# A change to a kernel

A Trainium2 kernel in Tile. Each change is traced through the code before it is run; then its result is given, and at the end why.

## The inputs

From the reference program:

~~~python
D_MODEL = 1024
BATCH = 1
SEQ = 512
DEPTH = 1
DEC_BATCH = 1
DEC_SEQ = 32
PAST_LEN = 256
CHUNK = 64
HEAD_DIM = 64
A_HEADS = D_MODEL // HEAD_DIM
A_KV_HEADS = A_HEADS // 4
A_GROUP = A_HEADS // A_KV_HEADS
A_WINDOW = 128
A_PREV = A_WINDOW // CHUNK
B_HEADS = D_MODEL // HEAD_DIM
B_PREV = 8
B_REACH = B_PREV * CHUNK
REL_CLIP = 128
N_REL = 2 * REL_CLIP + 1
D_FF = 2816
CONV_W = 3
EPS = 1e-6
NEG_INF = -1e30
A_Q = A_HEADS * HEAD_DIM
A_KV = A_KV_HEADS * HEAD_DIM
B_W = B_HEADS * HEAD_DIM
N_IN = A_Q + 2 * A_KV + 3 * B_W + 2 * D_MODEL
SPLITS = (A_Q, A_Q + A_KV, A_Q + 2 * A_KV, A_Q + 2 * A_KV + B_W,
          A_Q + 2 * A_KV + 2 * B_W, A_Q + 2 * A_KV + 3 * B_W,
          A_Q + 2 * A_KV + 3 * B_W + D_MODEL)
kernel_name = 'hybrid_swa_sink_chunkband_convffn_step'
_drawn_inputs = setup_inputs
def setup_inputs(seed: int = 0) -> dict:
    key = jax.random.key(seed)
    ks = jax.random.split(key, 22)
    nrm = lambda k, shape, scale: scale * jax.random.normal(k, shape, jnp.float32)
    wa, wb = min(A_WINDOW, PAST_LEN), min(B_REACH, PAST_LEN)
    return {
        'x_prompt': nrm(ks[0], (BATCH, SEQ, D_MODEL), 1.0),
        'x_sample': nrm(ks[1], (DEC_BATCH, DEC_SEQ, D_MODEL), 1.0),
        'cache_a_k': nrm(ks[2], (DEPTH, DEC_BATCH, wa, A_KV_HEADS, HEAD_DIM), 1.0),
        'cache_a_v': nrm(ks[3], (DEPTH, DEC_BATCH, wa, A_KV_HEADS, HEAD_DIM), 1.0),
        'cache_b_k': nrm(ks[4], (DEPTH, DEC_BATCH, wb, B_HEADS, HEAD_DIM), 1.0),
        'cache_b_v': nrm(ks[5], (DEPTH, DEC_BATCH, wb, B_HEADS, HEAD_DIM), 1.0),
        'cache_ffn_conv': nrm(ks[6], (DEPTH, DEC_BATCH, CONV_W - 1, 2 * D_FF), 1.0),
        'norm1_g': 1.0 + nrm(ks[7], (DEPTH, D_MODEL), 0.02),
        'w_in': nrm(ks[8], (DEPTH, D_MODEL, N_IN), D_MODEL ** -0.5),
        'b_gate': nrm(ks[9], (DEPTH, 2 * D_MODEL), 0.02),
        'qn_a_g': 1.0 + nrm(ks[10], (DEPTH, HEAD_DIM), 0.02),
        'kn_a_g': 1.0 + nrm(ks[11], (DEPTH, HEAD_DIM), 0.02),
        'qn_b_g': 1.0 + nrm(ks[12], (DEPTH, HEAD_DIM), 0.02),
        'kn_b_g': 1.0 + nrm(ks[13], (DEPTH, HEAD_DIM), 0.02),
        'sinks_a': nrm(ks[14], (DEPTH, A_HEADS), 0.5),
        'rel_bias_b': nrm(ks[15], (DEPTH, N_REL, B_HEADS), 0.1),
        'w_out': nrm(ks[16], (DEPTH, D_MODEL, D_MODEL), D_MODEL ** -0.5),
        'norm2_g': 1.0 + nrm(ks[17], (DEPTH, D_MODEL), 0.02),
        'w_up': nrm(ks[18], (DEPTH, D_MODEL, 2 * D_FF), D_MODEL ** -0.5),
        'conv_w': nrm(ks[19], (DEPTH, CONV_W, 2 * D_FF), CONV_W ** -0.5),
        'conv_b': nrm(ks[20], (DEPTH, 2 * D_FF), 0.02),
        'w_down': nrm(ks[21], (DEPTH, D_FF, D_MODEL), D_FF ** -0.5),
    }
def setup_inputs(seed=0):
    import zlib
    import numpy as np
    out = dict(_drawn_inputs(seed))
    spreads = {}
    factors = {'norm1_g': 2.822,
     'b_gate': 8.0,
     'qn_a_g': 8.0,
     'kn_a_g': 2.754,
     'qn_b_g': 8.0,
     'kn_b_g': 2.8,
     'sinks_a': 34.472,
     'rel_bias_b': 8.0,
     'norm2_g': 2.814,
     'conv_b': 3.672,
     'cache_a_v': 7.834}
    for name, (base, spread) in spreads.items():
        noise = np.random.default_rng([zlib.crc32(name.encode()), seed]).standard_normal(out[name].shape)
        drawn = base * np.exp(spread * noise) if base else spread * noise
        out[name] = __import__('jax').numpy.asarray(drawn.astype(out[name].dtype))
    for name, factor in factors.items():
        out[name] = (out[name] * factor).astype(out[name].dtype)
    return out
~~~

## The kernel

This version passes the check below. Parts that the changes do not touch are left out, as marked.

~~~python
import heapq
from contextlib import ExitStack, nullcontext
import numpy as np
import concourse.bass as bass
import concourse.tile as tile
from concourse import mybir
F32 = mybir.dt.float32
F32R = mybir.dt.float32r
AF = mybir.ActivationFunctionType
ALU = mybir.AluOpType
PSUM = bass.MemoryType.PSUM
D = 1024
NP = 512
NS = 32
T = NP + NS
HALVES = ((0, 272), (272, 272))
KC = D // 128
HEADS = 16
KV = 4
CA = 128
CB = 256
FF = 2816
UT = 2 * FF // 128
GT = FF // 128
PAIRS = 8
REST = GT - 2 * PAIRS
EARLY = 5
UNITS = PAIRS // 2
H = T // 2
EPS = 1e-6
NEG = -1e30
A_BLK = 80
B_BLK = 96
LN_EXP = "natural_log_exp_and_others"
QA, KA, VA, QB, KB, VB, GA, GB = 0, 8, 10, 12, 20, 28, 36, 44
_names = (("n2", 8), ("bg", 16), ("qk", 4), ("sink", 16), ("sink_s", 4),
          ("cw0", UT), ("cw1", UT), ("cw2", UT), ("cb", UT), ("cc", 2 * UT))
COL, _o = {}, 0
for _n, _w in _names:
    COL[_n] = (_o, _o + _w)
    _o += _w
NCOLS = _o
A_T = [(0, 0, 128, 128)] + [(128 + 256 * (t - 1), 128 * (t - 1), 256, 0) for t in range(1, 4)]
B_OFF = [0, 128, 384, 768]
LAT_FIRST, LAT_ROW = 9.15, 0.35
LAT_SQ, LAT_NORM, LAT_DMA = 2.9, 6.89, 3.63
LAT_Z, LAT_SOFT, LAT_PT = 6.55, 9.34, 4.75
LAT_SOFT_S, LAT_PTS = 8.46, 1.1
PACE_A, PACE_B, PACE_S = 7.09, 5.87, 1.44
WARM = 7
START = "x0a w0 x0b x1 w1 x2 w0 x3 w1 x4 x5 x6 x7"
FIRST = 3
RESCALE = 8
GATES_B = (1, 2, 12, 12)
SOONER = 300
LATER = -300
class Stream:
    def __init__(self, nc):
        self.nc = nc
        self.clock, self.seq, self.next = 0.0, 0, 0.0
        self.tasks, self.heads = [], []
        self.live = {}
    def matmul(self, out, lhsT, rhs, **kw):
        n = 1
        for d in rhs.shape[1:]:
            n *= d
        self.clock += max(n / 2350, 0.108)
        return self.nc.tensor.matmul(out, lhsT=lhsT, rhs=rhs, **kw)
    def transpose(self, out, src, ident):
        self.clock += 0.109
        return self.nc.tensor.transpose(out, src, ident)
    def run(self, gen):
        for wait in gen:
            heapq.heappush(self.tasks, (self.clock + wait, self.seq, gen))
            self.seq += 1
            break
    def queue(self, fetch, start, needs, pace, ahead=0):
        self.heads.insert(len(self.heads) - ahead, [fetch, start, needs, None, pace])
        self.prefetch()
    def reserve(self, name, n, limit):
        while self.live.get(name, 0) + n > limit:
            self.idle()
        self.live[name] = self.live.get(name, 0) + n
    def release(self, name, n):
        self.live[name] -= n
    def prefetch(self):
        for h in self.heads[:2]:
            if h[0] is not None:
                h[3] = h[0]()
                h[0] = None
    def ready(self, now):
        if not self.heads or self.clock < self.next:
            return False
        return all(n and n[0] <= now for n in self.heads[0][2])
    def step(self):
        if self.tasks and self.tasks[0][0] <= self.clock:
            self.run(heapq.heappop(self.tasks)[2])
        elif self.ready(self.clock):
            _, start, _, loaded, pace = self.heads.pop(0)
            self.next = self.clock + pace
            self.run(start(loaded))
            self.prefetch()
    def idle(self):
        before = len(self.tasks), len(self.heads), self.seq
        self.step()
        if before == (len(self.tasks), len(self.heads), self.seq):
            self.clock += 0.1
    def flush(self):
        while self.tasks or self.heads:
            self.idle()
def body(ctx, tc, a, o):
    nc = tc.nc
    pe = Stream(nc)
    mm, transpose = pe.matmul, pe.transpose
    act = nc.scalar.activation
    V, G = nc.vector, nc.gpsimd
    rr = lambda t: t.bitcast(F32)
    const = ctx.enter_context(tc.tile_pool(name="const", bufs=1))
    wp = ctx.enter_context(tc.tile_pool(name="wp", bufs=2))
    xp = ctx.enter_context(tc.tile_pool(name="xp", bufs=1))
    psd = ctx.enter_context(tc.tile_pool(name="psd", bufs=3, space=PSUM))
    psa = ctx.enter_context(tc.tile_pool(name="psa", bufs=5, space=PSUM))
    n1 = const.tile([128, 8], F32, name="n1")
    nc.scalar.preload_act_table_set(LN_EXP)
    def bank(pool):
        return pool.tile([128, 512], F32, name="ps")
    loads = {}
    def load(out, src, kind="x"):
        with tc.issue_after(loads[kind].ins) if kind in loads else nullcontext():
            loads[kind] = nc.sync.dma_start(out=out, in_=src)
    plan = []
    for u in range(13):
        for g in range(4):
            if GATES_B[g] == u:
                plan += [GB + 2 * g, GB + 2 * g + 1]
        if u < 4:
            if u % 2 == 0:
                plan += [KA + u // 2, VA + u // 2]
            plan += [QA + 2 * u, QA + 2 * u + 1, GA + 2 * u, GA + 2 * u + 1]
        elif u < 12:
            plan += [QB + u - 4, KB + u - 4, VB + u - 4]
    sources = [a["w_in"][m] for m in plan] + [a["w_out"][m] for m in range(8)]
    ffn = len(sources)
    gate_order = list(range(2 * PAIRS, GT)) + [j + e * PAIRS for j in range(PAIRS) for e in range(2)]
    for i in gate_order:
        sources += [a["w_up"][i], a["w_up"][GT + i]]
    sources += [a["w_down"][m] for m in range(KC * REST // 8)]
    W = {}
    state = {"prepped": 0, "used": 0}
    def prep(n):
        raw = wp.tile([128, 1024], F32, name="w_raw", bufs=2)
        hi = wp.tile([128, 1024], F32R, name="w_hi")
        lo = wp.tile([128, 1024], F32R, name="w_lo")
        W[n] = (hi, lo)
        cuts = (0, 256, 1024) if n < 2 else (0, 1024)
        for c in map(slice, cuts, cuts[1:]):
            load(raw[:, c], sources[n][:, c])
            if n < ffn:
                G.tensor_scalar(hi[:, c], raw[:, c], 1.0, 1.0, ALU.mult, ALU.mult)
            else:
                nc.scalar.copy(hi[:, c], raw[:, c])
            V.tensor_tensor(lo[:, c], raw[:, c], rr(hi)[:, c], ALU.subtract)
            yield
    def prep_next():
        with tc.high_priority(LATER):
            for _ in prep(state["prepped"]):
                pass
        state["prepped"] += 1
    def weights():
        n = state["used"]
        state["used"] += 1
        while state["prepped"] < min(n + 3, len(sources)):
            prep_next()
        return W.pop(n)
    def triple(ps, w, k, c0, cn, first, last):
        ks = slice(128 * k, 128 * k + 128)
        xs, xl = (x[:, c0:c0 + cn] for x in moving[k])
        mm(ps[:, :cn], lhsT=w[0][:, ks], rhs=xs, start=first, stop=False)
        mm(ps[:, :cn], lhsT=w[0][:, ks], rhs=xl, start=False, stop=False)
        mm(ps[:, :cn], lhsT=w[1][:, ks], rhs=xs, start=False, stop=last)
    assert FIRST + 2 <= RESCALE
    moving = [None] * KC
    early, norm_done, scaled = [], [], []
    def dense(evac, pool=None):
        if not norm_done:
            return dense_first(evac)
        if early:
            pool = psa
            early.clear()
        w = weights()
        for s, (c0, cn) in enumerate(HALVES):
            ps = bank(pool or psd)
            for k in range(KC):
                triple(ps, w, k, c0, cn, k == 0, k == KC - 1)
                if k == KC - 1:
                    evac(s, c0, cn, ps[:, :cn])
                if xt:
                    rescale(state["used"], s, k)
                pe.step()
    def rescale(n, s, k):
        if n == RESCALE - 1 and k % 2 == 0:
            j = 4 * s + k // 2
            with tc.issue_after(state["left"].ins):
                V.tensor_tensor(xt[j], xt[j], rstd, ALU.mult)
        half = HALVES[0] if (n, s) == (RESCALE, 1) else HALVES[1] if (n, s) == (RESCALE + 1, 0) else None
        if half:
            c = slice(half[0], half[0] + half[1])
            row_split(k, xt[k][:, c], "n1", *(t[:, c] for t in moving[k]))
            if k == KC - 1:
                scaled.append(n)
                if n > RESCALE:
                    xt.clear()
    def interleaved(halves, ks):
        for k in ks:
            for ps, w, s in halves:
                triple(ps, w, k, *HALVES[s], k == 0, k == KC - 1)
                pe.step()
# ... lines 218 to 227 left out
        for i, (ps, _, s) in enumerate(halves):
            c0, cn = HALVES[s]
            early[i // 2][0](s, c0, cn, ps[:, :cn])
    def leave(z, ps, c0, cn):
        if not scaled:
            state["left"] = V.tensor_tensor(z, ps, rstd[:, c0:c0 + cn], ALU.mult)
            return state["left"]
        return nc.scalar.copy(z, ps)
    cols = const.tile([128, NCOLS], F32, name="cols")
    def col(name, i):
        return n1[:, i:i + 1] if name == "n1" else cols[:, COL[name][0] + i:COL[name][0] + i + 1]
    ident = const.tile([128, 128], F32, name="ident")
    ones = const.tile([128, 128], F32R, name="ones")
    V.memset(rr(ones), 1.0 / D)
    bdiag = const.tile([128, 128], F32R, name="bdiag")
# ... lines 243 to 245 left out
    eps = const.tile([128, 1], F32, name="eps")
    V.memset(eps, EPS)
    gains = const.tile([128, 4], F32, name="gains")
    qk0 = COL["qk"][0]
    def newton(st, cn, pool):
        y = pool.tile([128, 272], F32, name="t_y")[:, :cn]
        act(y, st, AF.Ln, bias=eps)
        act(y, y, AF.Exp, scale=-0.5)
        b = pool.tile([128, 272], F32, name="t_b")[:, :cn]
        act(b, y, AF.Square)
        V.scalar_tensor_tensor(b, st, eps, b, ALU.add, ALU.mult)
        return b, y
    def row_split(k, x, gname, h=None, l=None):
        if h is None:
            h = xp.tile([128, T], F32R, name=f"xh{k}")
            l = xp.tile([128, T], F32R, name=f"xl{k}")
        act(h, x, AF.Identity, scale=col(gname, k))
        V.scalar_tensor_tensor(l, x, col(gname, k), rr(h), ALU.mult, ALU.subtract)
        return h, l
    class RowNorm:
        def __init__(self, slots, tmp):
            self.slots, self.tmp, self.n, self.sums = slots, tmp, 0, []
            self.r = xp.tile([128, T], F32, name="rstd")
        def row(self, x, e):
            q = self.slots.tile([128, T], F32, name="s")
# ... lines 271 to 282 left out
        def finish(self):
            yield LAT_FIRST if xt else LAT_ROW
            with tc.high_priority(SOONER):
                for c0, cn in HALVES:
                    st = bank(psa)[:, :cn]
                    mm(st, lhsT=rr(ones), rhs=self.sum[:, c0:c0 + cn], start=True, stop=True)
                    rs = self.r[:, c0:c0 + cn]
                    b, y = newton(st, cn, self.tmp)
                    V.scalar_tensor_tensor(rs, b, -3.0, y, ALU.add, ALU.mult)
                    V.tensor_scalar(rs, rs, -0.5, 1.0, ALU.mult, ALU.mult)
            norm_done.append(True)
    mix = ctx.enter_context(ExitStack())
    sp = mix.enter_context(tc.tile_pool(name="sp", bufs=19, side="right"))
    att = ctx.enter_context(ExitStack())
    ap = att.enter_context(tc.tile_pool(name="ap", bufs=2))
    slot = lambda dt=F32: sp.tile([128, T], dt, name="s")
# ... lines 299 to 301 left out
        mm(warm, lhsT=zeros[:, :128], rhs=zeros[:, :512], start=i == 0, stop=i == WARM - 1)
# ... lines 303 to 305 left out
    for step in START.split():
# ... lines 307 to 309 left out
        else:
            c = {"": slice(0, T), "a": slice(0, HALVES[0][1]), "b": slice(HALVES[0][1], T)}[step[2:]]
            load(xt[n][:, c], a["x"][n][:, c])
            if c.start == 0:
                moving[n] = [xp.tile([128, T], F32R, name=f"x{p}{n}") for p in "hl"]
# ... lines 315 to 326 left out
    def head_norm(gi, write):
        def task(s, c0, cn, ps):
            z = ap.tile([128, 272], F32, name="z", bufs=4)[:, :cn]
            sq = ap.tile([128, 272], F32, name="t_sq", bufs=2)[:, :cn]
            sqh = ap.tile([128, 272], F32R, name="t_sqh")[:, :cn]
            sql = ap.tile([128, 272], F32R, name="t_sql")[:, :cn]
# ... lines 333 to 345 left out
            zn = ap.tile([128, 272], F32, name="zn")[:, :cn]
# ... lines 347 to 349 left out
        def evac(s, c0, cn, ps):
            pe.run(task(s, c0, cn, ps))
        return evac
    def split(dst_hi, dst_lo, src, e=V):
        nc.scalar.copy(dst_hi, src)
        e.tensor_tensor(dst_lo, src, rr(dst_hi), ALU.subtract)
    def dup(t, own, other):
        nc.sync.dma_start(out=rr(t)[other], in_=rr(t)[own])
    def pair_rows():
        return ((0, slice(0, 64), slice(64, 128)), (1, slice(64, 128), slice(0, 64)))
    def load_q(stacks, sample, ready):
        def write(s, c0, cn, zn):
            n = min(cn, NP - c0)
            for hh, own, other in pair_rows():
                q = stacks[hh]
                nc.scalar.copy(q[own, c0:c0 + n], zn[own, :n])
                V.tensor_tensor(q[other, c0:c0 + n], zn[own, :n], rr(q)[own, c0:c0 + n], ALU.subtract)
            if s == 1:
                sample(zn[:, NP - c0:NP - c0 + NS])
                ready.append(pe.clock + LAT_NORM)
        return write
# ... lines 371 to 386 left out
        def evac(s, c0, cn, ps):
            leave(z[:, c0:c0 + cn], ps, c0, cn)
            if s == 1:
                pe.run(task())
        return evac
    def softmax(p, tiles, mx, sinkcol):
        n = len(tiles)
        nm = ap.tile([128, 4], F32, name="nm", bufs=3)[:, :n]
        V.tensor_scalar(nm, mx, -1.0, 1.0, ALU.mult, ALU.mult)
        sm = ap.tile([128, 4], F32, name="sm", bufs=4)[:, :n]
        for t, sl in enumerate(tiles):
            act(p[:, sl], p[:, sl], AF.Exp, bias=nm[:, t:t + 1], accum_out=sm[:, t:t + 1])
        if sinkcol is not None:
            es = ap.tile([128, 4], F32, name="es", bufs=3)[:, :n]
            act(es, nm, AF.Exp, bias=sinkcol)
            V.tensor_tensor(sm, sm, es, ALU.add)
        rc = ap.tile([128, 4], F32, name="rc", bufs=3)[:, :n]
        V.reciprocal(rc, sm)
        for t, sl in enumerate(tiles):
            G.tensor_scalar(p[:, sl], p[:, sl], rc[:, t:t + 1], 1.0, ALU.mult, ALU.mult)
    def scores(out, lhs, rhs, bias, floor, mx):
        ps = bank(psa)
        n = len(lhs)
        for i in range(n):
            mm(ps[:, :rhs[i].shape[1]], lhsT=lhs[i], rhs=rhs[i], start=i == 0, stop=i == n - 1)
        ps = ps[:, :out.shape[1]]
        V.tensor_tensor_reduce(out=out, in0=ps, in1=bias, op0=ALU.add, op1=ALU.max, scale=1.0,
                               scalar=floor, accum_out=mx)
    def transposed(p, blocks, n):
        ps = bank(psa)
        for src, dst in blocks:
            transpose(ps[:, dst:dst + 128], p[:, src:src + 128], ident)
        h = ap.tile([128, 512], F32R, name="pt_h", bufs=3)
        l = ap.tile([128, 512], F32R, name="pt_l", bufs=3)
        nc.scalar.copy(h[:, :n], ps[:, :n])
        V.tensor_tensor(l[:, :n], ps[:, :n], rr(h)[:, :n], ALU.subtract)
        return h, l
    def fold(po, dst, hh, n):
        own, other = ((slice(0, 64), slice(64, 128)), (slice(64, 128), slice(0, 64)))[hh]
        t = ap.tile([128, 512], F32, name="t_o", bufs=2)
        nc.scalar.copy(t[own, :n], po[other])
        V.tensor_tensor(dst[own], po[own], t[own, :n], ALU.add)
    def fetch(name, i, cols, src):
        t = ap.tile([128, cols], F32, name=name)
        v = t[:, :src.shape[1]]
        load(v, src, "bias")
        return v
    def attend_prompt(q, kh, kl, bias, floor, sinkcol, geo, groups, vt, hh, dst, dh, scored, done):
        p = ap.tile([128, 1280], F32, name="p")
        mx = ap.tile([128, 4], F32, name="mx", bufs=4)
        tiles = []
        for t, (pc, k0, n, bc) in enumerate(geo):
# ... lines 439 to 447 left out
        for blocks, n, _ in groups:
# ... lines 449 to 453 left out
        for (h, l), (_, _, prods) in zip(pts, groups):
# ... lines 455 to 462 left out
    def attend_sample(lhs, rhs, bias, floor, sinkcol, nb, rows, pv, dst, scored, done):
        n = nb * rows
        p = ap.tile([128, 288], F32, name="p_s", bufs=1)[:, :n]
        mx = ap.tile([128, 1], F32, name="mx_s")
# ... lines 467 to 471 left out
        ps = bank(psa)[:rows, :nb * 128]
        for b in range(nb):
            transpose(ps[:, 128 * b:128 * b + 128], p[:, rows * b:rows * b + rows], ident)
        pt = ap.tile([128, 3, 128], F32, name="pts", bufs=2)[:rows, :nb]
# ... lines 476 to 496 left out
    def after(x, y):
        tc.add_manual_dep(x.ins, y.ins.name,
                          mybir.DependencyInfo(mybir.DependencyClass.Sync, mybir.DependencyReason.DATA),
                          reason="batch")
    def gates(base, ids, done):
        zs, evs = [], []
        for i in ids:
            z = slot()
            def evac(s, c0, cn, ps, z=z):
                evs.append(leave(z[:, c0:c0 + cn], ps, c0, cn))
# ... lines 507 to 516 left out
    class Join:
        def __init__(self, n, fn):
            self.n, self.fn, self.zs = n, fn, None
        def gate(self, zs):
            self.zs = zs
            self.one()
        def one(self):
            self.n -= 1
            if self.n == 0:
                self.fn(self.zs)
    def load_ka(t):
        pe.reserve("k", 4, 8)
        pe.reserve("ks", 2, 2)
        kh = [ap.tile([128, NP], F32R, name="k", bufs=8) for _ in range(2)]
        kl = [ap.tile([128, NP], F32R, name="k", bufs=8) for _ in range(2)]
        sh = [ap.tile([128, 288], F32R, name="ks_hi")[:, :NS + CA] for _ in range(2)]
        sl = [ap.tile([128, 288], F32R, name="ks_lo")[:, :NS + CA] for _ in range(2)]
        raw = ap.tile([128, CB], F32, name="c_k", bufs=1)[:, :CA]
# ... lines 535 to 553 left out
    def load_va(t):
        pe.reserve("v", 2, 4)
        pe.reserve("vs", 2, 6)
        vt = ap.tile([128, 4, 2, 2, 64], F32R, name="v")
        vs = ap.tile([128, 3, 128], F32, name="v_s", bufs=3)[:A_BLK, :2]
        ready = []
        dense(load_v(vt, vs, a["ca_v"][t], o["va"][t], NP - CA, ready))
        return vt, vs, ready
    joins = [Join(4, None) for _ in range(KC)]
    def gates_b(g):
        def done(zs):
            for u in range(2):
                joins[2 * g + u].gate(zs[u])
        gates(8, (2 * g, 2 * g + 1), done)
    def gates_at(u):
        for g in range(4):
            if GATES_B[g] == u:
                gates_b(g)
    def group_a(j, ka, va):
        half = j % 2
        kh, kl, vt, vs = ka[0][half], ka[1][half], va[0], va[1]
        qsam = ap.tile([128, 4, NS], F32R, name="q_sa")
        oa = [slot() for _ in range(2)]
        def join(gz):
            for u in range(2):
                G.tensor_tensor(gz[u], gz[u], oa[u], ALU.mult)
                gate_part[2 * j + u] = gz[u]
        both = Join(6, join)
# ... lines 582 to 584 left out
        def scored():
            pe.release("q", 1)
            kuse.one()
        def finished():
            vuse.one()
            both.one()
        def finished_s():
            pe.release("vs", 1)
            both.one()
        for u in range(2):
            pe.reserve("q", 2, 5)
            st2 = [ap.tile([128, NP], F32R, name="q", bufs=5) for _ in range(2)]
            ready = []
            qready.append(ready)
            def sample(zn, u=u):
                for hh, own, other in pair_rows():
                    h = 2 * u + hh
                    nc.scalar.copy(qsam[own, h], zn[own])
                    V.tensor_tensor(qsam[other, h], zn[own], rr(qsam)[own, h], ALU.subtract)
            for hh in range(2):
                h = 4 * j + 2 * u + hh
                def start(bias, u=u, hh=hh, st2=st2, h=h):
                    sc = col("sink", h)
                    return attend_prompt(st2[hh], kh, kl, bias, sc, sc, a_geo, a_groups, vt, half,
                                         oa[u], hh, scored, finished)
                pe.queue(lambda h=h: fetch("bias", h, 512, a["alibi"][h]), start, (ready, ka[2], va[2]), PACE_A)
            dense(head_norm(0, load_q(st2, sample, ready)))
        def pv(po, pt):
            for hh, own, _ in pair_rows():
                for b in range(2):
                    mm(po[own], lhsT=vs[:, b, 64 * half:64 * half + 64],
                       rhs=pt[:, b].rearrange("p (u h q) -> p u h q", u=2, h=2)[:, :, hh, :],
                       start=b == 0, stop=b == 1, skip_group_check=True)
# ... lines 618 to 630 left out
    qs_hi = [const.tile([128, 128], F32R, name=f"qs_hi{i}") for i in range(4)]
    qs_lo = [const.tile([128, 128], F32R, name=f"qs_lo{i}") for i in range(4)]
    for x in qs_hi + qs_lo:
        V.memset(rr(x), 0.0)
    def pair_b(i, ob, one):
# ... lines 636 to 638 left out
        st2 = [ap.tile([128, NP], F32R, name="q", bufs=5) for _ in range(2)]
        qr, kr, vr = [], [], []
        def sample(zn):
            for hh, own, _ in pair_rows():
                c = 64 * (i % 2) + 32 * hh
                split(qs_hi[u][own, c:c + NS], qs_lo[u][own, c:c + NS], zn[own])
# ... lines 645 to 647 left out
        kh = [ap.tile([128, NP], F32R, name="k", bufs=8) for _ in range(2)]
        kl = [ap.tile([128, NP], F32R, name="k", bufs=8) for _ in range(2)]
        ks_hi = ap.tile([128, 288], F32R, name="ks_hi")
        ks_lo = ap.tile([128, 288], F32R, name="ks_lo")
        raw = ap.tile([128, CB], F32, name="c_k", bufs=1)
# ... lines 653 to 669 left out
        vt = ap.tile([128, 4, 2, 2, 64], F32R, name="v")
        vs = ap.tile([128, 3, 128], F32, name="v_s", bufs=3)[:B_BLK]
        def scored():
            pe.release("q", 1)
            pe.release("k", 2)
        def finished():
            pe.release("v", 1)
            one()
        for hh in range(2):
            def start(bias, hh=hh):
                return attend_prompt(st2[hh], kh[hh], kl[hh], bias, -3.0e38, None, b_geo, b_groups, vt, hh,
                                     ob, hh, scored, finished)
# ... lines 682 to 684 left out
    def group_b(g):
        obs = [slot(), slot()]
        def join(i, u):
            def run(z):
                (G if i < 6 else V).tensor_tensor(z, z, obs[u], ALU.mult)
                V.tensor_tensor(z, z, gate_part[i], ALU.add)
                h, l = slot(F32R), slot(F32R)
                split(h, l, z)
                mixed[i] = (h, l)
            return run
        for u in range(2):
            joins[2 * g + u].fn = join(2 * g + u, u)
        def scored_s():
            pe.release("ks", 2)
            pe.release("qs", 2)
        def finished_s():
            pe.release("vs", 4)
            for u in range(2):
                joins[2 * g + u].one()
        pairs = []
# ... lines 705 to 708 left out
        def pv(po, pt):
            for u in range(2):
                for hh, own, _ in pair_rows():
                    h = 2 * u + hh
                    for b in range(3):
                        mm(po[own, u], lhsT=pairs[u][0][:, b, own], rhs=pt[:, b, NS * h:NS * h + NS],
                           start=b == 0, stop=b == 2, skip_group_check=True)
        lhs, rhs = [], []
        for u in range(2):
            v = (2 * g + u) % 4
            lhs += [qs_hi[v], qs_hi[v], qs_lo[v]]
            rhs += [pairs[u][1], pairs[u][2], pairs[u][1]]
        pe.queue(lambda: fetch("bias_s", g, 288, a["rel_s"][g]),
                 lambda bias: attend_sample(lhs, rhs, bias, -3.0e38, None, 3, B_BLK, pv,
                                            obs, scored_s, finished_s),
                 pairs[1][3], PACE_S, 2)
    for g in range(4):
        group_b(g)
    gates_at(12)
    lag = 2
    w0, w1 = weights(), weights()
    halves = [(bank(psd), w0, 0), (bank(psd), w0, 1), (bank(psd), w1, 0), (bank(psa), w1, 1)]
    for k in range(KC):
        while mixed[k] is None:
            pe.idle()
        moving[k] = mixed[k]
        interleaved(halves[:2], (k,))
        if k >= lag:
# ... lines 737 to 741 left out
    fp = att.enter_context(tc.tile_pool(name="fp", bufs=50, reuse_waits="tile"))
    ft = att.enter_context(tc.tile_pool(name="ft", bufs=1, reuse_waits="tile"))
    x1 = [fp.tile([128, T], F32, name="s") for _ in range(KC)]
    for m in range(KC):
        load(x1[m], a["x"][m])
    norm = RowNorm(fp, ft)
    rstd2 = norm.r
    rows = [None] * KC
    def residual(m):
        def evac(s, c0, cn, ps):
            xs = x1[m][:, c0:c0 + cn]
            V.tensor_tensor(xs, ps, xs, ALU.add)
            if s == 1:
                rows[m] = row_split(m, x1[m], "n2")
                norm.row(x1[m], lambda k, n: V)
        return evac
    for i, (ps, _, s) in enumerate(halves):
        c0, cn = HALVES[s]
        residual(i // 2)(s, c0, cn, ps[:, :cn])
    for m in range(2, KC):
        dense(residual(m))
    moving[:] = rows
    norm_done.clear()
    mix.close()
    gp = mix.enter_context(tc.tile_pool(name="gp", bufs=19, side="right", reuse_waits="tile"))
    us = [ft.tile([128, T + 2], F32, name=f"u{i}") for i in range(2)]
    for u in us:
        V.memset(u[:, 0:2], 0.0)
    state_u = ft.tile([128, UT, 4], F32, name="state_u")
    gated = []
    carry = ft.tile([128, UT, 2], F32, name="carry")
    per = lambda name: cols[:, slice(*COL[name])]
    state_c = per("cc").rearrange("p (m r) -> p m r", r=2)
    t = ft.tile([128, UT], F32, name="t_c")
    late_g = lambda *x: tc.keep_in_program_order(G.tensor_tensor(*x))
    for r in range(2):
        late_g(carry[:, :, r], per("cw0"), state_c[:, :, r], ALU.mult)
        late_g(carry[:, :, r], carry[:, :, r], per("cb"), ALU.add)
    late_g(t, per("cw1"), state_c[:, :, 1], ALU.mult)
    late_g(carry[:, :, 0], carry[:, :, 0], t, ALU.add)
    def conv(m, n, done):
        u = us[n % 2]
        def evac(s, c0, cn, ps):
            V.tensor_tensor(u[:, 2 + c0:2 + c0 + cn], ps, rstd2[:, c0:c0 + cn], ALU.mult)
            if s == 0:
                return
            G.tensor_scalar(state_u[:, m, 0:2], u[:, NP:NP + 2], 1.0, 1.0, ALU.mult, ALU.mult)
            G.tensor_scalar(state_u[:, m, 2:4], u[:, T:T + 2], 1.0, 1.0, ALU.mult, ALU.mult)
            c = fp.tile([128, T], F32, name="s")
            act(c, u[:, 0:T], AF.Identity, scale=col("cw0", m), bias=col("cb", m))
            V.scalar_tensor_tensor(c, u[:, 1:T + 1], col("cw1", m), c, ALU.mult, ALU.add)
            G.tensor_scalar(c[:, NP:NP + 1], carry[:, m, 0:1], 1.0, 1.0, ALU.mult, ALU.mult)
            G.tensor_scalar(c[:, NP + 1:NP + 2], u[:, NP + 2:NP + 3], col("cw1", m), carry[:, m, 1:2],
                            ALU.mult, ALU.add)
            V.scalar_tensor_tensor(c, u[:, 2:T + 2], col("cw2", m), c, ALU.mult, ALU.add)
            done(c)
        dense(evac, psa if n % 2 else psd)
    rest, pairs = [], []
    homes = [gp] * 19 + [fp] * (7 * EARLY + 2 * REST - 19) + [f"x{p}{k}" for k in range(KC) for p in "hl"]
    def home():
        h = homes.pop(0) if homes else fp
        return xp.tile([128, T], F32R, name=h) if isinstance(h, str) else h.tile([128, T], F32R, name="s")
    def make_pair(v1, v2):
        b11, b12, b21, b22 = (v[:, c:c + H] for v in (v1, v2) for c in (0, H))
        t13, t24 = (fp.tile([128, T], F32, name="s") for _ in range(2))
        first, *wide = home(), (home(), home()), (home(), home()), (home(), home())
        nc.scalar.copy(first[:, :H], b11)
        V.tensor_tensor(first[:, H:], b11, rr(first)[:, :H], ALU.subtract)
        split(*wide[0], v2)
        V.tensor_tensor(t13[:, :H], b11, b12, ALU.subtract)
        V.tensor_tensor(t13[:, H:], b12, b22, ALU.subtract)
        split(*wide[1], t13)
        V.tensor_tensor(t24[:, :H], b22, t13[:, :H], ALU.add)
        V.tensor_tensor(t24[:, H:], b21, t24[:, :H], ALU.subtract)
        split(*wide[2], t24)
        ops = {"b11": (first[:, :H], first[:, H:])}
        for names, hl in zip((("b21", "b22"), ("t1", "t3"), ("t2", "t4")), wide):
            for e, name in enumerate(names):
                ops[name] = tuple(x[:, e * H:e * H + H] for x in hl)
        pairs.append(ops)
    late = []
    for n, i in enumerate(gate_order):
        part = []
        def value(c, part=part):
            act(c, c, AF.Gelu)
            part.append(c)
        def gate(c, part=part, n=n):
            v = part[0]
            V.tensor_tensor(v, v, c, ALU.mult)
            if n < REST:
                h, l = home(), home()
                split(h, l, v)
                rest.append((h, l))
                return
            late.append(v)
            if n % 2 and len(pairs) < EARLY:
                make_pair(*late)
                late.clear()
        conv(i, 2 * n, value)
        conv(GT + i, 2 * n + 1, gate)
    nc.sync.dma_start(out=o["conv"], in_=state_u)
    for j in range(0, len(late), 2):
        make_pair(late[j], late[j + 1])
    def sums():
        for n in range(KC // 2 * UNITS):
            raw = wp.tile([128, 1024], F32, name="w_raw", bufs=2)
            load(raw, a["w_pair"][n])
            wc, wd, wa, wb = (raw[:, 256 * e:256 * e + 256] for e in range(4))
            s13, s24 = (fp.tile([128, 2, 256], F32, name="s") for _ in range(2))
            s1, s3, s2, s4 = s13[:, 0], s13[:, 1], s24[:, 0], s24[:, 1]
            V.tensor_tensor(s13, raw[:, 256:768].rearrange("p (e c) -> p e c", e=2),
                            wc.unsqueeze(1).to_broadcast([128, 2, 256]), ALU.add)
            V.tensor_tensor(s2, s1, wa, ALU.add)
            V.tensor_tensor(s4, s2, wb, ALU.add)
            for x in (wa, s2, s3, s1, wb, wd, s4):
                w = fp.tile([128, 2, 256], F32R, name="s")
                nc.scalar.copy(w[:, 0], x)
                V.tensor_tensor(w[:, 1], x, rr(w)[:, 0], ALU.subtract)
                ready.append(w)
                yield
    ready = []
    making = sums()
    def operand(n, ahead=10):
        while len(ready) <= n + ahead:
            with tc.high_priority(LATER):
                if next(making, 0) == 0:
                    break
        return ready[n]
    held = {}
    def block(n):
        if n // 8 not in held:
            held[n // 8] = weights()
        hi, lo = held[n // 8]
        ks = slice(128 * (n % 8), 128 * (n % 8) + 128)
        return hi[:, ks], lo[:, ks]
    for m in range(KC):
        ps = [bank(psa if m % 2 else psd) for _ in HALVES]
        for k in range(REST):
            for s, (c0, cn) in enumerate(HALVES):
                hi, lo = block(m * REST + k)
                gh, gl = (x[:, c0:c0 + cn] for x in rest[k])
                mm(ps[s][:, :cn], lhsT=hi, rhs=gh, start=k == 0, stop=False)
                mm(ps[s][:, :cn], lhsT=hi, rhs=gl, start=False, stop=False)
                mm(ps[s][:, :cn], lhsT=lo, rhs=gh, start=False, stop=k == REST - 1)
        for s, (c0, cn) in enumerate(HALVES):
            V.tensor_tensor(x1[m][:, c0:c0 + cn], ps[s][:, :cn], x1[m][:, c0:c0 + cn], ALU.add)
        if m == KC - 2:
            operand(0)
    FACTORS = ("b11", "t2", "t3", "t1", "b21", "t4", "b22")
    nbank, nprod = 0, 0
    for m in range(0, KC, 2):
        (y11, y12), (y21, y22) = ((x[:, :H], x[:, H:]) for x in x1[m:m + 2])
        ps = []
        for _ in FACTORS:
            ps.append(bank(psd if nbank % 8 < 3 else psa)[:, :H])
            nbank += 1
        p1 = ft.tile([128, 272], F32, name="t_y")
        v2 = ft.tile([128, 272], F32, name="t_b")
        v3 = ft.tile([128, 272], F32, name="t_v")
        def leave(e):
            add, sub = ALU.add, ALU.subtract
            tt = V.tensor_tensor
            if e == 0:
                nc.scalar.copy(p1, ps[0])
                G.tensor_tensor(y11, y11, p1, add)
            elif e == 1:
                tt(v2, ps[1], p1, sub)
                tt(y12, y12, v2, sub)
            elif e == 2:
                tt(v3, ps[2], v2, add)
                tt(y22, y22, v3, add)
                G.tensor_tensor(y21, y21, v3, add)
            elif e == 3:
                tt(y22, y22, ps[3], sub)
                tt(y12, ps[3], y12, add)
                store(1, 1)
            else:
                y, r, h = ((y11, 0, 0), (y21, 1, 0), (y12, 0, 1))[e - 4]
                tt(y, ps[e], y, add)
                store(r, h)
        def store(r, h):
            nc.sync.dma_start(out=o["y"][m + r, :, h * H:h * H + H], in_=x1[m + r][:, h * H:h * H + H])
        for u in range(UNITS):
            for e, name in enumerate(FACTORS):
                w = operand(nprod)
                nprod += 1
                for j in range(2):
                    xh, xl = pairs[2 * u + j][name]
                    ks = slice(128 * j, 128 * j + 128)
                    first, last = (u, j) == (0, 0), (u, j) == (UNITS - 1, 1)
                    mm(ps[e], lhsT=w[:, 0, ks], rhs=xh, start=first, stop=False)
                    mm(ps[e], lhsT=w[:, 0, ks], rhs=xl, start=False, stop=False)
                    mm(ps[e], lhsT=w[:, 1, ks], rhs=xh, start=False, stop=last)
                if u == UNITS - 1:
                    leave(e)
def _tiles(w):
    k, m = w.shape
    return np.ascontiguousarray(
        w.reshape(k // 128, 128, m // 128, 128).transpose(2, 1, 0, 3).reshape(m // 128, 128, k))
def _layout(i):
    f = {n: np.asarray(v) for n, v in i.items()}
    r = {}
    x = np.zeros((T, D), np.float32)
    x[:NP] = f["x_prompt"][0]
    x[NP:] = f["x_sample"][0]
    r["x"] = np.ascontiguousarray(x.T).reshape(KC, 128, T)
    r["w_in"] = _tiles(f["w_in"][0])
    r["w_out"] = _tiles(f["w_out"][0])
    r["w_up"] = _tiles(f["w_up"][0])
    wd = _tiles(f["w_down"][0]).reshape(KC, 128, GT, 128)
    tail = wd[:, :, 2 * PAIRS:].transpose(0, 2, 1, 3)
    r["w_down"] = np.ascontiguousarray(
        tail.reshape(KC * REST // 8, 8, 128, 128).transpose(0, 2, 1, 3).reshape(-1, 128, 1024))
    pair = wd[:, :, :2 * PAIRS].reshape(KC // 2, 2, 128, 2, UNITS, 2, 128)
    r["w_pair"] = np.ascontiguousarray(
        pair[:, ::-1].transpose(0, 4, 2, 1, 3, 5, 6).reshape(KC // 2 * UNITS, 128, 1024))
    c = np.zeros((128, NCOLS), np.float32)
    def put(name, v):
        c[:, COL[name][0]:COL[name][1]] = v
    r["n1"] = np.ascontiguousarray(f["norm1_g"][0].reshape(8, 128).T)
    put("n2", f["norm2_g"][0].reshape(8, 128).T)
    put("bg", f["b_gate"][0].reshape(16, 128).T)
    for n, name in enumerate(("qn_a_g", "qn_b_g", "kn_a_g", "kn_b_g")):
        c[0:64, COL["qk"][0] + n] = f[name][0]
        c[64:128, COL["qk"][0] + n] = f[name][0]
# ... lines 967 to 970 left out
    for t in range(3):
        put(f"cw{t}", f["conv_w"][0, t].reshape(UT, 128).T)
    put("cb", f["conv_b"][0].reshape(UT, 128).T)
    put("cc", f["cache_ffn_conv"][0, 0].reshape(2, UT, 128).transpose(2, 1, 0).reshape(128, 2 * UT))
    r["cols"] = c
    r["ident"] = np.eye(128, dtype=np.float32)
    r["ca_k"] = np.ascontiguousarray(f["cache_a_k"][0, 0].reshape(CA, 2, 128).transpose(1, 2, 0))
    r["cb_k"] = np.ascontiguousarray(f["cache_b_k"][0, 0].reshape(CB, 8, 128).transpose(1, 2, 0))
    va = np.zeros((2 * A_BLK, 256), np.float32)
    va[NS:] = f["cache_a_v"][0, 0].reshape(CA, 256)
    r["ca_v"] = np.ascontiguousarray(va.reshape(2, A_BLK, 2, 128).transpose(2, 1, 0, 3))
    vb = np.zeros((3 * B_BLK, 1024), np.float32)
    vb[NS:] = f["cache_b_v"][0, 0].reshape(CB, 1024)
    r["cb_v"] = np.ascontiguousarray(vb.reshape(3, B_BLK, 8, 128).transpose(2, 1, 0, 3))
    slopes = np.float32(2.0) ** (np.float32(-8.0) * np.arange(1, HEADS + 1, dtype=np.float32) / np.float32(HEADS))
    q = np.arange(128)[:, None]
# ... lines 987 to 993 left out
    als = -slopes[:, None, None] * np.abs(dist).astype(np.float32)[None]
    r["alibi_s"] = np.ascontiguousarray(als.reshape(KV, 128, CA + NS)).astype(np.float32)
    table = f["rel_bias_b"][0]
    k = np.arange(512)[None, :]
    idx = np.clip(q + 384 - k, -128, 128) + 128
    rel = np.ascontiguousarray(table[idx].transpose(2, 0, 1))
    rel[:, (q < 64) & (k >= 448)] = NEG
    r["rel"] = rel
    pos_b = np.concatenate([np.arange(CB, CB + NS), np.arange(CB)])
    idx = np.clip(np.arange(NS)[:, None] + CB - pos_b[None, :], -128, 128) + 128
    r["rel_s"] = np.ascontiguousarray(table[idx].transpose(2, 0, 1)).reshape(4, 128, CB + NS)
    return r
_OUTS = {"y": (KC, 128, T), "ka": (2, 128, CA + NS), "va": (2, 128, CA + NS),
         "kb": (8, 128, T), "vb": (8, 128, T), "conv": (128, UT, 4)}
def kernel(**inputs):
    import concourse.bacc as bacc
    from concourse.bass_utils import run_bass_kernel_spmd
    nc = bacc.Bacc("TRN2", target_bir_lowering=False, num_devices=1, dynamic_dma_scratch_size=1024)
    arrays, a, o = {}, {}, {}
    for name, v in _layout(inputs).items():
        arrays[f"in_{name}"] = v
        a[name] = nc.dram_tensor(f"in_{name}", v.shape, mybir.dt.from_np(v.dtype), kind="ExternalInput").ap()
    for name, shape in _OUTS.items():
        o[name] = nc.dram_tensor(f"out_{name}", shape, F32, kind="ExternalOutput").ap()
# ... lines 1018 to 1021 left out
    def tokens(t, c0, c1, shape):
        return np.ascontiguousarray(t[:, :, c0:c1].transpose(2, 0, 1)).reshape(shape)
    conv = out["conv"].transpose(2, 1, 0).reshape(4, 2 * FF)
# ... lines 1025 to 1039 left out
~~~

## The check

Each version is built for the chip and then run in the instruction-level simulator with its race detector on. The run must end, and the outputs must be finite and agree with the reference within bounds. A version can fail by a data race, a semaphore race, a deadlock, NaN or inf, wrong values, a read of memory that it has not written, or a refusal by the build. The simulator fills memory that was never written with NaN and refuses most reads of bytes that still belong to an earlier tile. Tile gives a tile its slot at its first write; tiles of one tag take their slots in the order in which the code first writes them, while other ready work may be reordered; a deadlock over slots is found when the kernel is built.

## Change 1, to the kernel above

~~~diff
--- before.py
+++ after.py
@@ -24,9 +24,13 @@
 GT = FF // 128
 PAIRS = 8
 REST = GT - 2 * PAIRS
-EARLY = 5
 UNITS = PAIRS // 2
 H = T // 2
+SHARED = (7, 9, 11, 13, 15, 17)
+AHEAD_UP = 6
+TAKE = {17: 6, 18: 1, 19: 1, 20: 1, 21: 1}
+HOMES = lambda g, f: [f] * 3 + [g] * 7 + [f] * 7 + [g] * 6 + [f] * 1 + [g] * 6
+RESCALE2 = 6
 EPS = 1e-6
 NEG = -1e30
 A_BLK = 80
@@ -142,8 +146,9 @@
     sources = [a["w_in"][m] for m in plan] + [a["w_out"][m] for m in range(8)]
     ffn = len(sources)
     gate_order = list(range(2 * PAIRS, GT)) + [j + e * PAIRS for j in range(PAIRS) for e in range(2)]
-    for i in gate_order:
-        sources += [a["w_up"][i], a["w_up"][GT + i]]
+    for n, i in enumerate(gate_order):
+        if n not in SHARED:
+            sources += [a["w_up"][i], a["w_up"][GT + i]]
     sources += [a["w_down"][m] for m in range(KC * REST // 8)]
     W = {}
     state = {"prepped": 0, "used": 0}
@@ -779,25 +784,123 @@
         late_g(carry[:, :, r], carry[:, :, r], per("cb"), ALU.add)
     late_g(t, per("cw1"), state_c[:, :, 1], ALU.mult)
     late_g(carry[:, :, 0], carry[:, :, 0], t, ALU.add)
-    def conv(m, n, done):
+    def conv_end(m, u, done, own):
+        G.tensor_scalar(state_u[:, m, 0:2], u[:, NP:NP + 2], 1.0, 1.0, ALU.mult, ALU.mult)
+        G.tensor_scalar(state_u[:, m, 2:4], u[:, T:T + 2], 1.0, 1.0, ALU.mult, ALU.mult)
+        c = own.tile([128, T], F32, name="s")
+        act(c, u[:, 0:T], AF.Identity, scale=col("cw0", m), bias=col("cb", m))
+        V.scalar_tensor_tensor(c, u[:, 1:T + 1], col("cw1", m), c, ALU.mult, ALU.add)
+        G.tensor_scalar(c[:, NP:NP + 1], carry[:, m, 0:1], 1.0, 1.0, ALU.mult, ALU.mult)
+        G.tensor_scalar(c[:, NP + 1:NP + 2], u[:, NP + 2:NP + 3], col("cw1", m), carry[:, m, 1:2],
+                        ALU.mult, ALU.add)
+        V.scalar_tensor_tensor(c, u[:, 2:T + 2], col("cw2", m), c, ALU.mult, ALU.add)
+        done(c)
+    def conv(m, n, done, own):
         u = us[n % 2]
         def evac(s, c0, cn, ps):
-            V.tensor_tensor(u[:, 2 + c0:2 + c0 + cn], ps, rstd2[:, c0:c0 + cn], ALU.mult)
-            if s == 0:
-                return
-            G.tensor_scalar(state_u[:, m, 0:2], u[:, NP:NP + 2], 1.0, 1.0, ALU.mult, ALU.mult)
-            G.tensor_scalar(state_u[:, m, 2:4], u[:, T:T + 2], 1.0, 1.0, ALU.mult, ALU.mult)
-            c = fp.tile([128, T], F32, name="s")
-            act(c, u[:, 0:T], AF.Identity, scale=col("cw0", m), bias=col("cb", m))
-            V.scalar_tensor_tensor(c, u[:, 1:T + 1], col("cw1", m), c, ALU.mult, ALU.add)
-            G.tensor_scalar(c[:, NP:NP + 1], carry[:, m, 0:1], 1.0, 1.0, ALU.mult, ALU.mult)
-            G.tensor_scalar(c[:, NP + 1:NP + 2], u[:, NP + 2:NP + 3], col("cw1", m), carry[:, m, 1:2],
-                            ALU.mult, ALU.add)
-            V.scalar_tensor_tensor(c, u[:, 2:T + 2], col("cw2", m), c, ALU.mult, ALU.add)
-            done(c)
+            if n < RESCALE2:
+                V.tensor_tensor(u[:, 2 + c0:2 + c0 + cn], ps, rstd2[:, c0:c0 + cn], ALU.mult)
+            else:
+                nc.scalar.copy(u[:, 2 + c0:2 + c0 + cn], ps)
+            if s == 1:
+                conv_end(m, u, done, own)
         dense(evac, psa if n % 2 else psd)
+    scaled_x, plain, forms = [], [], []
+    def with_norm(k):
+        x = fp.tile([128, T], F32, name="s")
+        V.scalar_tensor_tensor(x, x1[k], col("n2", k), rstd2, ALU.mult, ALU.mult)
+        h, l = (fp.tile([128, T], F32R, name="s") for _ in range(2))
+        split(h, l, x)
+        scaled_x.append(x)
+        plain.append((h, l))
+    def sums_of(v1, v2, t13, t24):
+        b11, b12, b21, b22 = (v[:, c:c + H] for v in (v1, v2) for c in (0, H))
+        V.tensor_tensor(t13[:, :H], b11, b12, ALU.subtract)
+        V.tensor_tensor(t13[:, H:], b12, b22, ALU.subtract)
+        V.tensor_tensor(t24[:, :H], b22, t13[:, :H], ALU.add)
+        V.tensor_tensor(t24[:, H:], b21, t24[:, :H], ALU.subtract)
+    def form(j):
+        t13, t24 = (fp.tile([128, T], F32, name="s") for _ in range(2))
+        sums_of(scaled_x[2 * j], scaled_x[2 * j + 1], t13, t24)
+        ops = {}
+        for e, (names, t) in enumerate(((("t1", "t3"), t13), (("t2", "t4"), t24))):
+            h, l = (xp.tile([128, T], F32R, name=f"x{p}{2 * j + e}") for p in "hl")
+            split(h, l, t)
+            for i, name in enumerate(names):
+                ops[name] = tuple(x[:, i * H:i * H + H] for x in (h, l))
+        for e, names in enumerate((("b11", "b12"), ("b21", "b22"))):
+            for i, name in enumerate(names):
+                ops[name] = tuple(x[:, i * H:i * H + H] for x in plain[2 * j + e])
+        forms.append(ops)
+    def sums_up():
+        for n in range(len(SHARED)):
+            wc, wd, wa, wb = (fp.tile([128, T], F32, name="s")[:, :512] for _ in range(4))
+            for e, w in enumerate((wc, wd, wa, wb)):
+                load(w, a["w_shared"][n, :, 512 * e:512 * e + 512])
+            s1, s2, s3, s4 = (fp.tile([128, T], F32, name="s")[:, :512] for _ in range(4))
+            def both(x):
+                h, l = (fp.tile([128, T], F32R, name="s")[:, :512] for _ in range(2))
+                split(h, l, x)
+                ready_up.append((h, l))
+            both(wa)
+            yield
+            V.tensor_tensor(s1, wc, wd, ALU.add)
+            V.tensor_tensor(s2, s1, wa, ALU.add)
+            both(s2)
+            yield
+            both(s1)
+            yield
+            V.tensor_tensor(s3, wc, wa, ALU.add)
+            both(s3)
+            yield
+            both(wb)
+            yield
+            V.tensor_tensor(s4, s2, wb, ALU.add)
+            both(s4)
+            yield
+            both(wd)
+            yield
+    ready_up, used_up = [], []
+    making_up = sums_up()
+    def ahead_up(n):
+        while len(ready_up) < len(used_up) + n:
+            with tc.high_priority(LATER):
+                if next(making_up, 0) == 0:
+                    break
+    def shared(m1, m2, nth, done1, done2, own):
+        pool = psa if nth % 2 else psd
+        ba, bb, bc = (bank(pool)[:, :H] for _ in range(3))
+        p0, q1, e = (ft.tile([128, 272], F32, name=x) for x in ("t_y", "t_b", "t_v"))
+        (y11, y12), (y21, y22) = ((u[:, 2:2 + H], u[:, 2 + H:2 + T]) for u in us)
+        tt = V.tensor_tensor
+        def product(ps, name, first):
+            ahead_up(AHEAD_UP)
+            h, l = ready_up[len(used_up)]
+            used_up.append(name)
+            for j in range(KC // 2):
+                ks = slice(128 * j, 128 * j + 128)
+                xh, xl = forms[j][name]
+                mm(ps, lhsT=h[:, ks], rhs=xh, start=first and j == 0, stop=False, skip_group_check=True)
+                mm(ps, lhsT=h[:, ks], rhs=xl, start=False, stop=False, skip_group_check=True)
+                mm(ps, lhsT=l[:, ks], rhs=xh, start=False, stop=j == KC // 2 - 1, skip_group_check=True)
+        product(bb, "b11", True)
+        nc.scalar.copy(p0, bb)
+        product(ba, "t2", True)
+        nc.scalar.copy(q1, ba)
+        product(bb, "t1", False)
+        nc.scalar.copy(e, bb)
+        product(ba, "t3", False)
+        tt(y22, ba, e, ALU.subtract)
+        product(bc, "b21", True)
+        tt(y11, bc, p0, ALU.add)
+        product(bb, "b22", False)
+        tt(y12, bb, q1, ALU.subtract)
+        conv_end(m1, us[0], done1, own)
+        product(ba, "t4", False)
+        tt(y21, ba, p0, ALU.subtract)
+        conv_end(m2, us[1], done2, fp)
     rest, pairs = [], []
-    homes = [gp] * 19 + [fp] * (7 * EARLY + 2 * REST - 19) + [f"x{p}{k}" for k in range(KC) for p in "hl"]
+    homes = [f"x{p}{k}" for k in range(KC) for p in "hl"] + HOMES(gp, fp)
     def home():
         h = homes.pop(0) if homes else fp
         return xp.tile([128, T], F32R, name=h) if isinstance(h, str) else h.tile([128, T], F32R, name="s")
@@ -808,40 +911,60 @@
         nc.scalar.copy(first[:, :H], b11)
         V.tensor_tensor(first[:, H:], b11, rr(first)[:, :H], ALU.subtract)
         split(*wide[0], v2)
-        V.tensor_tensor(t13[:, :H], b11, b12, ALU.subtract)
-        V.tensor_tensor(t13[:, H:], b12, b22, ALU.subtract)
+        sums_of(v1, v2, t13, t24)
         split(*wide[1], t13)
-        V.tensor_tensor(t24[:, :H], b22, t13[:, :H], ALU.add)
-        V.tensor_tensor(t24[:, H:], b21, t24[:, :H], ALU.subtract)
         split(*wide[2], t24)
         ops = {"b11": (first[:, :H], first[:, H:])}
         for names, hl in zip((("b21", "b22"), ("t1", "t3"), ("t2", "t4")), wide):
             for e, name in enumerate(names):
                 ops[name] = tuple(x[:, e * H:e * H + H] for x in hl)
         pairs.append(ops)
-    late = []
+    gated, made = [], [0]
+    def take(n):
+        for _ in range(n):
+            j = made[0]
+            if j < REST:
+                if j >= len(gated):
+                    return
+                h, l = home(), home()
+                split(h, l, gated[j])
+                rest.append((h, l))
+            else:
+                j = REST + 2 * (j - REST)
+                if j + 1 >= len(gated):
+                    return
+                make_pair(gated[j], gated[j + 1])
+            made[0] += 1
+    tile_no = 0
     for n, i in enumerate(gate_order):
         part = []
+        own = gp if n <= max(SHARED) else fp
         def value(c, part=part):
             act(c, c, AF.Gelu)
             part.append(c)
-        def gate(c, part=part, n=n):
+        def gate(c, part=part):
             v = part[0]
             V.tensor_tensor(v, v, c, ALU.mult)
-            if n < REST:
-                h, l = home(), home()
-                split(h, l, v)
-                rest.append((h, l))
-                return
-            late.append(v)
-            if n % 2 and len(pairs) < EARLY:
-                make_pair(*late)
-                late.clear()
-        conv(i, 2 * n, value)
-        conv(GT + i, 2 * n + 1, gate)
+            gated.append(v)
+        if n in SHARED:
+            shared(i, GT + i, SHARED.index(n), value, gate, own)
+        else:
+            for e, (m, done) in enumerate(((i, value), (GT + i, gate))):
+                conv(m, tile_no, done, own if e == 0 else fp)
+                if 1 <= tile_no <= 4:
+                    with_norm(2 * tile_no - 2)
+                    with_norm(2 * tile_no - 1)
+                if tile_no == RESCALE2 - 1:
+                    moving[:] = plain
+                if RESCALE2 <= tile_no < RESCALE2 + 4:
+                    form(tile_no - RESCALE2)
+                if tile_no >= RESCALE2 + 4 and len(used_up) < 7 * len(SHARED):
+                    ahead_up(AHEAD_UP)
+                tile_no += 1
+        if n >= max(SHARED):
+            take(TAKE.get(n, 1))
     nc.sync.dma_start(out=o["conv"], in_=state_u)
-    for j in range(0, len(late), 2):
-        make_pair(late[j], late[j + 1])
+    take(GT)
     def sums():
         for n in range(KC // 2 * UNITS):
             raw = wp.tile([128, 1024], F32, name="w_raw", bufs=2)
@@ -948,6 +1071,10 @@
     r["w_in"] = _tiles(f["w_in"][0])
     r["w_out"] = _tiles(f["w_out"][0])
     r["w_up"] = _tiles(f["w_up"][0])
+    up = r["w_up"].reshape(2, GT, 128, KC // 2, 2, 128)
+    order = list(range(2 * PAIRS, GT)) + [j + e * PAIRS for j in range(PAIRS) for e in range(2)]
+    r["w_shared"] = np.ascontiguousarray(
+        up[::-1][:, [order[n] for n in SHARED]].transpose(1, 2, 0, 4, 3, 5).reshape(len(SHARED), 128, 2048))
     wd = _tiles(f["w_down"][0]).reshape(KC, 128, GT, 128)
     tail = wd[:, :, 2 * PAIRS:].transpose(0, 2, 1, 3)
     r["w_down"] = np.ascontiguousarray(
~~~

### Trace

1. Hunks in order.
- Constants: `EARLY` goes; `SHARED`, `AHEAD_UP`, `TAKE`, `HOMES`, `RESCALE2` come.
- `sources`: six gate positions drop their two `w_up` tiles.
- `conv_end`/`conv`: `c` comes from `own` (gp or fp); from tile 6 the evac is a ScalarE copy.
- `with_norm`, `form`: fp tag "s" (50 slots), xp tags `xh*`/`xl*` (1 slot each), read `rstd2`.
- `sums_up`, `shared`: fp, input `w_shared`, three banks of psd or psa, `t_y`/`t_b`/`t_v`, `us`.
- `homes`, `make_pair`, `take`, gate loop: gp tag "s" (19 slots) now holds value tiles and homes.
- `_layout`: builds `w_shared`.

2. Do the weights stay in step? 16 unshared positions give 32 `w_up` sources and 32 `conv` calls in the same order; `shared` calls no `weights()`. They match.

3. Normalisation. n=0..6 are tiles 0..13. `with_norm` runs after tiles 1..4 for k=0..7. `moving[:] = plain` follows tile 5, and `n < RESCALE2` multiplies by `rstd2` for tiles 0..5 only, so every tile is scaled once. `form(0..3)` after tiles 6..9 rewrites `xh0..xl7`, whose earlier contents (`rows`) were last read in tile 5. Whether `finish` has written `rstd2` before `with_norm(0)` is decided in `dense_first` and `row`, which are left out.

4. Layout. `up[::-1]` puts the gate tile first; the transpose gives (n, p, side, k parity, j, c). So wc=gate even k, wd=gate odd, wa=value even, wb=value odd, 512 columns each. With b11, b12 the even row's halves and b21, b22 the odd row's, t1=b11−b12, t3=b12−b22, t2=b11−b12+b22, t4=b21−t2.

5. Do the seven products give the right sums? Yields come as wa, s2, s1, s3, wb, s4, wd; products as b11, t2, t1, t3, b21, b22, t4. With a, b, c, d for the weights, s1=c+d, s2=a+c+d, s3=a+c, s4=a+b+c+d.
- y11 = b·b21 + a·b11.
- y22 = s2·t2 + s3·t3 − a·b11 − s1·t1: a cancels, c gives b12, d gives b22.
- y12 = a·b11 + s1·t1 + s4·b22 − s2·t2: a gives b12, b gives b22, c and d cancel.
- y21 = s2·t2 + s3·t3 + d·t4 − a·b11: a cancels, c gives b11, d gives b21.
All four are the wanted products. y11 and y12 are written before `conv_end(m1, us[0], ...)`, y22 and y21 before `conv_end(m2, us[1], ...)`.

6. PSUM in `shared`. `product(bb, "t1", False)` adds to a bank after `stop=True` and after `nc.scalar.copy(p0, bb)`. The Trainium skill, PSUM — Partial Sum Buffer, states that the last-matmul flag leaves the written bits set, that engine accesses do not change them, and that a synchronised read in mid-group is allowed. Each of `ba`, `bb`, `bc` has its own bank and one `start=True`; Tile orders the copy before the next matmul on that tile. Each `tt` has one PSUM input, 272 columns fit a bank, and three banks fit psd's 3.

7. fp during the shared phase. Standing: `x1` 8, `plain` 16. Up to tile 9: `scaled_x` 8, two temporaries, one gate tile, 35. From tile 10 `scaled_x` is free; six or seven hi/lo pairs (14), four raw tiles, at most three sums, one gate tile: 24+14+4+3+1 = 46 of 50. This fits.

8. Homes. The list has 16 xp names plus 3f, 7g, 7f, 6g, 1f, 6g, 46 entries. `take(6)` at n=17 uses 12 (`xh0..xl5`, released by the last `shared`). Then seven per pair:
- pair 0 (n=18, gated 6,7): 4 xp, 3 fp;
- pair 1 (n=19, gated 8,9): 7 gp;
- pair 2 (n=20, gated 10,11): 7 fp;
- pair 3 (n=21, gated 12,13): 6 gp, 1 fp;
- pair 4 (`take(GT)`, gated 14,15): 6 gp, and the seventh, `wide[2]` lo, falls to fp by `homes.pop(0) if homes else fp`;
- pairs 5..7: all fp.

9. gp by hand. `own = gp if n <= max(SHARED)` puts the value tiles of n=0..17 in gp: 18 of 19. `take(6)` releases six: 12. Pair 0 releases two: 10. Pair 1 adds 7 and releases 2: 15. Pair 2: 13. Pair 3 adds 6 and releases 2, never above 19: 17, made of 13 homes and gated 14..17.

10. Does pair 4 find six gp slots? `first` makes 18, `wide[0]` hi 19. `wide[0]` lo needs another. The two `t13` subtractions write an fp tile and may be moved ahead; they are the last readers of gated 14, so 18, then lo 19. After the `t24` lines gated 15 is released: 18. `wide[1]` hi makes 19. `wide[1]` lo needs a twentieth slot and `wide[2]` hi a twenty-first. The count agrees with `HOMES`: 7+6+6 = 19 gp homes fill the pool only once gated 16 and 17 are gone.

11. Who releases a gp slot? Gated 16 is read by pair 5's `nc.scalar.copy(first[:, :H], b11)`, gated 17 by its `split(*wide[0], v2)`; both are first writes of fp "s" tiles. Tiles of one tag are first written in code order, so they follow pair 4's `wide[2]` lo, also fp "s". That write, `e.tensor_tensor(dst_lo, src, rr(dst_hi), ALU.subtract)`, reads `wide[2]` hi, a gp tile behind `wide[1]` lo in gp's order. The cycle: `wide[1]` lo waits for a gp slot, the slot for pair 5's `first`, that for pair 4's `wide[2]` lo, that for `wide[2]` hi, that for `wide[1]` lo.

12. Could the homes of pairs 1 or 3 break the cycle? They are read by `pairs[2 * u + j][name]` for every m up to 6. The m=0 groups hold seven of eight banks until u=3 and need `pairs[4]` at u=2. No gp home is released before pair 4 exists, so the cycle stands.

13. Remaining places. fp up to n=21: 24, four value tiles, homes 3+7+1, two temporaries, one gate tile, at most 42; `plain` then leaves. The new tiles join existing tags with no larger shape than before (`t_v` was already in `ft`). New GpSimd lines touch SBUF only. `take(GT)` stops when `j + 1 >= len(gated)` at j=22, with 6 rest entries and 8 pairs.

14. Weighing. Algebra, PSUM use and fp counts close. The read of `rstd2` in `with_norm(0)` rests on unseen lines and is not counted. The gp shortage at pair 4 follows from printed lines, holds on every schedule under the tag order, and a slot deadlock is found at build, ahead of any run-time fault. The forecast is a deadlock over gp slots in `make_pair(gated[14], gated[15])`.

Verdict before the run: it deadlocks (chance of passing: 17 in 100).

### Result

The version deadlocked.

~~~text
DeadlockException: Deadlock detected!
Tile s_11388 (needed by I-11400, InstTensorTensor from kernel.py::360) is waiting for a slot of tag 's' (without tag= or offset=, a tile's tag is its name) of pool 'gp' (bufs=19); all of that tag's slots are held by s_10539, s_10708, s_11052, s_11053, s_11054, s_11055, s_11056, s_11057, s_11058, s_11362, s_11363, s_11364, s_11365, s_11366, s_11367, s_11384, s_11385, s_11386, s_11387.
Tile w_raw_11900 (needed by I-11901, InstDMACopy from kernel.py::134) is waiting for a slot of tag 'w_raw' (without tag= or offset=, a tile's tag is its name) of pool 'wp' (bufs=2); all of that tag's slots are held by w_raw_11770, w_raw_11798.
If the tiles on a line above must be live at the same time, raise bufs= for their tag or give some of them another tag.
  line 1145, in kernel: with tile.TileContext(nc, schedule_with_timeline_sim=True) as tc, ExitStack() as ctx:
~~~

## Trying a fix

Steps 10 and 11 found this. `s_10539` and `s_10708` are gated 16 and 17; beside them stand thirteen homes and four of pair 4's, and `s_11388` is its `wide[1]` lo. The repair must keep 16 and 17 out of gp; fp has room.

~~~diff
--- before.py
+++ after.py
@@ -939,5 +939,5 @@
     for n, i in enumerate(gate_order):
         part = []
-        own = gp if n <= max(SHARED) else fp
+        own = gp if n < max(SHARED) - 1 else fp
         def value(c, part=part):
             act(c, c, AF.Gelu)
~~~

Before pair 4, gp holds thirteen homes and gated 14 and 15. Four homes make 19; the last two follow the releases of 14 and 15, whose readers write fp temporaries ahead of pair 4's last home. The fp bounds rise by two, to 48 in the shared phase and 44 up to n=21, below 50; the finished homes and `x1` still take 41. The unseen order of `rstd2` remains the main risk, so passing is likely but not certain. Chance of passing: 79 in 100.

The patched version passed the check.

The run confirms that with gated 16 and 17 in fp, pair 4 finds its six gp slots and every output agrees; it does not prove the fp bounds of 48 and 44, and the patched version was not run on a chip. The patch cures the slot cycle and keeps every gp home. It gives up two fp slots between the value tiles' first writes and pair 5. The try's "must" is too strong: the order of homes in `HOMES` is another possible place to mend.

## Why change 1 failed

The rule comes from the check and the message: a slot of `gp` frees only after its tile's last use, and one tag's tiles are first written in code order, so the last reader of a tile that holds a slot must not wait, through a tag's write order or through its data, for the tile that needs that slot. The kernel above was protected because `c = fp.tile(...)` kept every value tile out of `gp`, whose 19 slots went to homes alone.

On a chip. The build stops while the instructions are being ordered, so no program exists and nothing reaches a chip.

The trace in hindsight. The forecast was right. Steps 10 and 11 decided it: "`wide[1]` lo needs a twentieth slot" is the tile that waits, and the holders number as step 10 counted. Step 3 left the `rstd2` read in `with_norm(0)` open on left-out lines, and step 6 took a synchronised PSUM read in mid-group as allowed on the word of the page it cites. The patched version differs only in the line that sets `own`, so the simulator bears out the `rstd2` read, the reads of `ba`, `bb` and `bc` in `shared` as written there (each after `stop=True`, with `skip_group_check=True`), and the algebra of step 5. The trace named no second fault, and none showed. It did not foresee the `w_raw` line of the message, a wait that the patch cleared as well.

To carry over. When a change puts short-lived tiles into a pool whose slots are also handed out to long-lived tiles from a fixed list, count live tiles at each first write, and check that the reader which releases each short-lived tile does not wait, through any chain of tag write orders and data, for the tile that needs its slot.
